# A change to a kernel

A Trainium2 kernel in raw Bass. Each change is traced through the code before it is run; then its result is given, and at the end why.

## The inputs

From the reference program:

~~~python
D_MODEL = 1024
BATCH = 1
SEQ = 1024
DEPTH = 1
N_MIXERS = 2
MLA_HEADS = 16
Q_LORA = 384
KV_LORA = 256
QK_NOPE = 64
QK_ROPE = 32
V_HEAD = 64
ROPE_THETA = 10000.0
Q_BLOCK = 128
MLA_IN = Q_LORA + KV_LORA + QK_ROPE
POOL_WINDOWS = (2, 4, 8, 16)
POOL_GROUPS = len(POOL_WINDOWS)
POOL_GROUP_DIM = D_MODEL // POOL_GROUPS
MOE_GROUPS = 4
EXPERTS_PER_GROUP = 8
N_EXPERTS = MOE_GROUPS * EXPERTS_PER_GROUP
MOE_TOP_K = 2
EXPERT_FF = D_MODEL // 4
DN_ALPHA = (2.0 * DEPTH) ** 0.25
DN_BETA = (8.0 * DEPTH) ** -0.25
LN_EPS = 1e-5
RMS_EPS = 1e-6
N_MLA_LAYERS = (DEPTH + N_MIXERS - 1) // N_MIXERS
N_POOL_LAYERS = DEPTH // N_MIXERS
kernel_name = 'hybrid_mla_pool_hmoe_deepnorm_adaln'
_drawn_inputs = setup_inputs
def setup_inputs(seed: int = 0) -> dict:
    key = jax.random.key(seed)
    ks = jax.random.split(key, 24)
    f32 = jnp.float32
    def nrm(k, shape, scale):
        return jax.random.normal(k, shape, f32) * scale
    offsets = jax.random.randint(ks[2], (BATCH, 1), 0, 1024, dtype=jnp.int32)
    positions = (offsets + jnp.arange(SEQ, dtype=jnp.int32)[None, :]).astype(jnp.int32)
    return {
        'x': nrm(ks[0], (BATCH, SEQ, D_MODEL), 1.0),
        'c': nrm(ks[1], (BATCH, D_MODEL), 1.0),
        'positions': positions,
        'w_mod': nrm(ks[3], (DEPTH, D_MODEL, 6 * D_MODEL), 0.5 * D_MODEL ** -0.5),
        'b_mod': nrm(ks[4], (DEPTH, 6 * D_MODEL), 0.01),
        'ln_g': 1.0 + nrm(ks[5], (DEPTH, 2, D_MODEL), 0.02),
        'ln_b': nrm(ks[6], (DEPTH, 2, D_MODEL), 0.01),
        'w_in': nrm(ks[7], (N_MLA_LAYERS, D_MODEL, MLA_IN), D_MODEL ** -0.5),
        'q_norm_g': 1.0 + nrm(ks[8], (N_MLA_LAYERS, Q_LORA), 0.02),
        'kv_norm_g': 1.0 + nrm(ks[9], (N_MLA_LAYERS, KV_LORA), 0.02),
        'w_uq': nrm(ks[10], (N_MLA_LAYERS, Q_LORA, MLA_HEADS * (QK_NOPE + QK_ROPE)), Q_LORA ** -0.5),
        'w_ukv': nrm(ks[11], (N_MLA_LAYERS, KV_LORA, MLA_HEADS * (QK_NOPE + V_HEAD)), KV_LORA ** -0.5),
        'w_o': nrm(ks[12], (N_MLA_LAYERS, MLA_HEADS * V_HEAD, D_MODEL), DN_BETA * (MLA_HEADS * V_HEAD) ** -0.5),
        'w_pool': nrm(ks[13], (N_POOL_LAYERS, POOL_GROUPS, POOL_GROUP_DIM, POOL_GROUP_DIM), DN_BETA * POOL_GROUP_DIM ** -0.5),
        'pool_scale': 1.0 + nrm(ks[14], (N_POOL_LAYERS, D_MODEL), 0.1),
        'w_group_router': nrm(ks[15], (DEPTH, D_MODEL, MOE_GROUPS), D_MODEL ** -0.5),
        'b_group_router': nrm(ks[16], (DEPTH, MOE_GROUPS), 0.01),
        'w_expert_router': nrm(ks[17], (DEPTH, D_MODEL, N_EXPERTS), D_MODEL ** -0.5),
        'b_expert_router': nrm(ks[18], (DEPTH, N_EXPERTS), 0.01),
        'w_gate': nrm(ks[19], (DEPTH, N_EXPERTS, D_MODEL, EXPERT_FF), D_MODEL ** -0.5),
        'w_up': nrm(ks[20], (DEPTH, N_EXPERTS, D_MODEL, EXPERT_FF), D_MODEL ** -0.5),
        'w_down': nrm(ks[21], (DEPTH, N_EXPERTS, EXPERT_FF, D_MODEL), DN_BETA * EXPERT_FF ** -0.5),
    }
def setup_inputs(seed=0):
    import zlib
    import numpy as np
    out = dict(_drawn_inputs(seed))
    spreads = {}
    factors = {'b_mod': 4.036,
     'ln_b': 3.02,
     'q_norm_g': 8.0,
     'kv_norm_g': 6.839,
     'b_group_router': 7.327,
     'b_expert_router': 5.462}
    for name, (base, spread) in spreads.items():
        noise = np.random.default_rng([zlib.crc32(name.encode()), seed]).standard_normal(out[name].shape)
        drawn = base * np.exp(spread * noise) if base else spread * noise
        out[name] = __import__('jax').numpy.asarray(drawn.astype(out[name].dtype))
    for name, factor in factors.items():
        out[name] = (out[name] * factor).astype(out[name].dtype)
    return out
~~~

## The kernel

This version passes the check below. Parts that the changes do not touch are left out, as marked.

~~~python
from contextlib import ExitStack
import numpy as np
import concourse.bass as bass
from concourse import mybir
F32, F32R, BF16, I32, U32 = mybir.dt.float32, mybir.dt.float32r, mybir.dt.bfloat16, mybir.dt.int32, mybir.dt.uint32
ALU = mybir.AluOpType
ACT = mybir.ActivationFunctionType
AX = mybir.AxisListType
P = 128
D = 1024
S = 1024
T = S // P
KD = D // P
H = 16
QL, KVL, NOPE, ROPE, VH = 384, 256, 64, 32, 64
HR = ROPE // 2
ZW = QL + KVL + ROPE
QH = NOPE + ROPE
KVH = NOPE + VH
# ... lines 20 to 25 left out
SCALE = float(QH) ** -0.5
# ... lines 27 to 35 left out
def build_trunk(nc, x, c, positions, w_mod, b_mod, ln_g, ln_b, w_in, q_norm_g, kv_norm_g, w_uq, w_ukv, w_o,
# ... lines 37 to 41 left out
    with ctx:
        def sb(name, shape, dt=F32):
            return ctx.enter_context(nc.sbuf_tensor(name, shape, dt))
        def sem(name):
            return ctx.enter_context(nc.semaphore(name))
        PS = ctx.enter_context(nc.psum_tensor("banks", [P, 8, 512], F32))
# ... lines 48 to 53 left out
        def parts_at(name, region_name, word, shape):
            return nc.alloc_sbuf_tensor_at(name, shape, F32R, offset=start_of[region_name] + 4 * word)
        reg_x = region("reg_x", T * D)
        reg_h = region("reg_h", T * D)
        reg_mod = region("reg_mod", 6 * D)
        reg_up = region("reg_up", 3 * H * QH + 2 * H * KVH)
        reg_lat = region("reg_lat", 5 * D)
        reg_work = region("reg_work", 11264)
        reg_klo = region("reg_klo", 2 * S)
        x_tok = reg_x[:].rearrange("p (t d) -> p t d", t=T)
        wo_sb = reg_x[:].rearrange("p (k d) -> p k d", k=KD)
        hT = reg_h[:].rearrange("p (k s) -> p k s", k=KD)
# ... lines 66 to 74 stand in the diff
        def work(n):
            at[0] += n
            assert at[0] <= 11264
# ... lines 78 to 99 stand in the diff
        work(2 * D)
        oT_hi = [parts_at(f"oT_hi{i}", "reg_work", i * D, [P, KD, P]) for i in range(2)]
        oT_lo = [parts_at(f"oT_lo{i}", "reg_mod", i * D, [P, KD, P]) for i in range(2)]
        wo_hi = parts_at("wo_hi", "reg_up", 0, [P, KD, D])
        wo_lo = parts_at("wo_lo", "reg_x", 0, [P, KD, D])
        h2T = work(D).rearrange("p (k q) -> p k q", k=KD)
        xs = [work(D) for _ in range(2)]
        g2p = work(D)
        r_buf = [work(D) for _ in range(2)]
        h2 = [work(D) for _ in range(2)]
# ... lines 110 to 133 left out
        ident = sb("ident", [P, P])
# ... lines 135 to 144 left out
        c_act = sb("c_act", [P, KD])
        mod_cols = sb("mod_cols", [P, 2 * KD])
        qg_col = sb("qg_col", [P, 3])
# ... lines 148 to 150 left out
        ang = sb("ang", [P, T, HR])
        turns = sb("turns", [P, T, HR])
        cos_t = sb("cos_t", [P, T, HR])
        sin_t = sb("sin_t", [P, T, HR])
# ... lines 155 to 215 left out
        ld_mod = [sem(f"ld_mod{i}") for i in range(MOD_BUFS)]
# ... lines 217 to 219 left out
        ld_up = sem("ld_up")
# ... lines 221 to 226 left out
        z_out = sem("z_out")
# ... lines 228 to 232 left out
        znT_out = sem("znT_out")
        ang_done = sem("ang_done")
        trig_done = sem("trig_done")
        krot_done = sem("krot_done")
        krT_done = sem("krT_done")
        krT_out = sem("krT_out")
        krT_lo = sem("krT_lo")
        lo_out = sem("lo_out")
        wo_split = sem("wo_split")
        wo_rest = sem("wo_rest")
# ... lines 243 to 249 stand in the diff
        inv_done = sem("inv_done")
# ... lines 251 to 253 left out
        o_out = sem("o_out")
# ... lines 255 to 303 left out
        ld_y = [sem(f"ld_y{i}") for i in range(T)]
# ... lines 305 to 311 stand in the diff
        shift_done = sem("shift_done")
        norm_done = sem("norm_done")
        scaled = sem("scaled")
        vec = sem("vec")
# ... lines 316 to 322 stand in the diff
            with nc.allow_non_contiguous_dma(reason="a vector of 1024 elements"):
                sp.dma_start(c_col[:], c.rearrange("o (k p) -> p (o k)", p=P)).then_inc(ld_c, 16)
            x_t = x[0].rearrange("(t p) d -> p t d", p=P)
            wm = w_mod[0].rearrange("(k p) n -> p k n", p=P)
            def load_mod(n):
# ... lines 328 to 334 stand in the diff
            sp.dma_start(acc[0:1, 0:2 * D], b_mod[:, 0:2 * D]).then_inc(ld_bmod[0], 16)
# ... lines 336 to 344 left out
            with nc.allow_non_contiguous_dma(reason="two vectors of at most 1024 elements"):
                sp.dma_start(qg_col[:], q_norm_g.rearrange("o (k p) -> p (o k)", p=P)).then_inc(ld_small, 16)
# ... lines 347 to 349 left out
            sp.dma_start(b_rt[:, 0:G], b_gr.broadcast_to([P, G])).then_inc(ld_small, 16)
# ... lines 351 to 361 stand in the diff
            for t in range(T):
                if t == 0:
                    sp.wait_ge(o_done, H * T)
# ... lines 365 to 376 left out
            def load_gate_up(e, b):
                for w, at0 in ((w_gate, 0), (w_up, FF)):
                    sp.dma_start(wgu[b][:, :, at0:at0 + FF],
                                 w[0, bass.ds(e, 1)].rearrange("o (p k) n -> p (o k) n", p=P)).then_inc(ld_gu[b], 16)
            def load_down(e, b):
                sp.dma_start(wdn[b], w_down[0, bass.ds(e, 1)].rearrange("o (p k) n -> p (o k) n", p=P)).then_inc(ld_dn[b], 16)
# ... lines 383 to 407 left out
            for t in range(T):
                for a, dst in ((0, ya), (1, yb)):
                    sp.dma_start(dst[t], y_rows[a * S + t * P:a * S + (t + 1) * P, :]).then_inc(ld_y[t], 16)
# ... lines 411 to 415 left out
        def _(pe):
            def mm(o, a, b, start, stop):
                return nc.tensor.matmul(o, a, b, start=start, stop=stop, skip_group_check=True)
# ... lines 419 to 436 left out
            def z_tile(t):
                b = 2 * (t % 2)
                if t >= 2:
                    pe.wait_ge(z_out, t - 1)
                for lo, hi in ((0, 512), (512, ZW)):
                    for k in range(KD):
                        ins = mm(PS[:, b + lo // 512, 0:hi - lo], hT[:, k, t * P:(t + 1) * P],
                                 win_sb[:, k, lo:hi], k == 0, k == KD - 1)
                ins.then_inc(z_done, 1)
            def zn_tile(t):
# ... lines 447 to 452 stand in the diff
                ins.then_inc(znT_done, 1)
# ... lines 454 to 460 left out
            def mm_parts(o, a_hi, a_lo, b_hi, b_lo, start, stop):
                mm(o, a_hi, b_hi, start, False)
                mm(o, a_hi, b_lo, False, False)
                return mm(o, a_lo, b_hi, False, stop)
            def project(m, hn, hp):
                bank = proj_bank(hn, m)
                if isinstance(hn, int) and hn == 0:
# ... lines 468 to 514 stand in the diff
                ins.then_inc(s_done, 1)
            def turn(h, i):
                pe.wait_ge(exp_done, h * T + (i + 1))
                for g in range(1 if i < 4 else 2):
                    n = group_at(i) + g
                    if not (isinstance(h, int) and h == 0 and n < 2):
                        pe.wait_ge(pT_out, h * 12 + (n - 1))
                    for k in range(4 * g, min(4 * g + 4, i + 1)):
                        ins = nc.tensor.transpose(PS[:, 4 + n % 2, (k % 4) * P:(k % 4 + 1) * P],
                                                  probs[i % 2][:, k * P:(k + 1) * P], ident[:])
# ... lines 525 to 532 left out
            def mod_row(m):
                sec, half = (2, 4, 3, 5)[m // 2], m % 2
# ... lines 535 to 538 left out
                mm(PS[:, 6, :], ones[:], acc[:, sec * D + half * 512:sec * D + half * 512 + 512], True, True).then_inc(bc_done, 1)
            def turn_o(t):
                pe.wait_ge(o_out, (H - 1) * T + t + 1)
                for half in range(2):
                    if t >= 1:
                        pe.wait_ge(oT_rest, 2 * t - 1 + half)
                    for k in range(4):
                        ins = nc.tensor.transpose(PS[:, half, k * P:(k + 1) * P],
                                                  o_tok[:, t, (half * 4 + k) * P:(half * 4 + k + 1) * P], ident[:])
# ... lines 548 to 557 stand in the diff
                    if i >= 1:
                        turn(h, i - 1)
                    elif not first:
                        turn(h - 1, T - 1)
                    if i >= 2:
# ... lines 563 to 575 stand in the diff
            head(0, 0, True, True)
            with pe.Fori(0, (H - 2) // 2) as hh:
                for q in range(2):
                    head(hh * 2 + (1 + q), 1 - q, False, True)
            head(H - 1, 1, False, False)
            pe.wait_ge(exp_done, (H - 1) * T + T - 1)
            turn_o(0)
            turn(H - 1, T - 1)
            values(H - 1, 1, T - 2)
            values(H - 1, 1, T - 1)
            pe.wait_ge(wo_rest, KD)
            def out_proj(t, half):
# ... lines 588 to 591 left out
                cols = slice(half * 512, (half + 1) * 512)
# ... lines 593 to 633 left out
            mm(PS[0:1, 5, 0:P], te_col[:], ident[:], True, True).then_inc(te_turned, 1)
# ... lines 635 to 690 left out
        def _(act):
            act.wait_ge(ld_c, 16)
            nc.scalar.activation(c_act[:], c_col[:], ACT.Silu).then_inc(c_ready, 1)
            act.wait_ge(cols_out, 1)
            for g in range(16):
                half, k = g // KD, g % KD
                act.wait_ge(xT_done, g + 1)
                nc.scalar.activation(hT[:, k, half * 512:(half + 1) * 512], PS[:, 4 + g % 4, :], ACT.Identity,
# ... lines 699 to 705 stand in the diff
                nc.scalar.activation(sq_junk, zs[t % 2][:, 0:QL], ACT.Square, scale=QL ** -0.5, accum_out=ms[:, t, 0:1]).then_inc(ms_done, 1)
                act.wait_ge(ms_done, 2 * t + 1)
                nc.scalar.activation(sq_junk[:, 0:KVL], zs[t % 2][:, QL:QL + KVL], ACT.Square, scale=KVL ** -0.5,
                                     accum_out=ms[:, t, 1:2]).then_inc(ms_done, 1)
                act.wait_ge(ms_done, 2 * t + 2)
                nc.scalar.activation(rms[:, t, :], ms[:, t, :], ACT.Sqrt, bias=eps_rms[:]).then_inc(rms_done, 1)
# ... lines 712 to 735 stand in the diff
                if not (isinstance(h, int) and h == 0 and i < 2):
                    act.wait_ge(pT_done, h * 12 + (group_at(i - 2) + (1 if 0 <= i - 2 < 4 else 2)))
                b, w = 2 * (i % 2), (i + 1) * P
                at0 = score_start(i)
                nc.scalar.activation(probs[i % 2][:, 0:w], PS[:, b:b + 2, :].rearrange("p a n -> p (a n)")[:, at0:at0 + w], ACT.Exp,
# ... lines 741 to 765 stand in the diff
            with act.Fori(0, (H - 2) // 2) as hh:
                for q in range(2):
                    head(hh * 2 + (1 + q), 1 - q, True)
            head(H - 1, 1, False)
            act.wait_ge(s_done, H * T)
            def oT_copy(t):
                if t >= 2:
                    act.wait_ge(yo_done, t - 1)
                for half in range(2):
                    act.wait_ge(oT_done, 2 * t + half + 1)
                    nc.scalar.activation(oT_hi[t % 2][:, half * 4:half * 4 + 4, :],
                                         PS[:, half, :].rearrange("p (k q) -> p k q", k=4), ACT.Copy).then_inc(oT_out, 1)
            def h2T_copy(t):
                act.wait_ge(std_in, t + 1)
                nc.scalar.activation(std[:, t:t + 1], mv[:, t, 1:2], ACT.Sqrt, bias=eps_ln[:]).then_inc(std_done, 1)
                for half in range(2):
# ... lines 782 to 784 left out
                    nc.scalar.activation(h2T[:, half * 4:half * 4 + 4, :],
                                         PS[:, 6 + half, :].rearrange("p (k q) -> p k q", k=4), ACT.Copy).then_inc(h2T_out, 1)
# ... lines 787 to 798 left out
            def rows_out(i, b):
                act.wait_ge(xgT_done, i * 2 + (b + 1))
                nc.scalar.activation(xgT[b][:, 0:4, :], PS[:, 0, :].rearrange("p (k q) -> p k q", k=4), ACT.Copy).then_inc(xgT_outA, 1)
# ... lines 802 to 812 left out
            for t in range(T):
# ... lines 814 to 816 left out
                nc.scalar.activation(ya[t], ya[t], ACT.Identity, bias=shift[:, t:t + 1],
                                     scale=rstd[:, T + t:T + t + 1]).then_inc(norm_done, 1)
        @block.vector
        def _(dve):
            links = [0]
            def then(ins):
                links[0] += 1
                ins.then_inc(vec, 1)
                dve.wait_ge(vec, links[0])
# ... lines 826 to 833 left out
            def mod_step(n):
                sec, k = n // KD, n % KD
                a = acc[:, sec * 2 * D:(sec + 1) * 2 * D]
# ... lines 837 to 843 stand in the diff
            dve.wait_ge(cols_done, 1)
# ... lines 845 to 849 left out
            then(dve_.tensor_tensor(ang[:], pos_f[:].unsqueeze(2).broadcast_to([P, T, HR]),
                                    freq[:].unsqueeze(1).broadcast_to([P, T, HR]), ALU.mult))
            then(dve_.tensor_scalar(turns[:], ang[:], float(1.0 / TWO_PI), ROUND, ALU.mult, ALU.add))
            then(dve_.tensor_scalar(turns[:], turns[:], -ROUND, None, ALU.add))
            for part in (TWO_PI_HI, TWO_PI_MID, TWO_PI_LO):
                then(dve_.scalar_tensor_tensor(out=ang[:], in0=turns[:], scalar=-part, in1=ang[:], op0=ALU.mult, op1=ALU.add))
            then(dve_.tensor_scalar(turns[:], ang[:], float(np.pi / 2), None, ALU.add))
            then(dve_.tensor_scalar(cos_t[:], turns[:], float(np.pi), -TWO_PI, ALU.is_gt, ALU.mult))
# ... lines 858 to 863 stand in the diff
                    dve.wait_ge(znT_done, t - 1)
# ... lines 865 to 867 left out
                dve_.tensor_copy(zs[t % 2][:, 0:QL + KVL], z_flat[:, 0:QL + KVL]).then_inc(z_out, 1)
# ... lines 869 to 874 left out
                then(dve_.reciprocal(rrms[:, t, :], rms[:, t, :]))
# ... lines 876 to 883 stand in the diff
                dve_.tensor_reduce(neg_max[:, i:i + 1], PS[:, b:b + 2, :].rearrange("p a n -> p (a n)")[:, at0:at0 + w], AX.X, ALU.max,
                                   negate=True).then_inc(max_done, 1)
            def turned(h, i):
                for g in range(1 if i < 4 else 2):
                    n = group_at(i) + g
                    dve.wait_ge(pT_done, h * 12 + (n + 1))
                    if g == 0 and not (isinstance(h, int) and h == 0 and i < 2):
                        dve.wait_ge(o_done, h * T + (i - 1))
# ... lines 892 to 907 stand in the diff
                dve.wait_ge(o_done, h * T + (i + 1))
                dve.wait_ge(inv_done, h * T + (i + 1))
                dve_.tensor_scalar(o_tok[:, i, bass.ds(h * VH, VH)], PS[:, 7, 0:VH], inv_sum[:, i:i + 1], None,
                                   ALU.mult).then_inc(o_out, 1)
            def mod_row(m):
                half = slice((m % 2) * 512, (m % 2) * 512 + 512)
# ... lines 914 to 922 left out
                elif m < 6:
# ... lines 924 to 926 left out
                    ins = dve_.tensor_scalar(g2p[:, half], src, 1.0, None, ALU.add)
# ... lines 928 to 937 stand in the diff
                    elif not first:
                        turned(h - 1, T - 1)
                    if i >= 2:
                        finish(h, hp, i - 2)
                    elif not first:
                        finish(h - 1, 1 - hp, T - 2 + i)
# ... lines 944 to 955 stand in the diff
                    head(hh * 2 + (1 + q), 1 - q, False, True)
            def oT_rests(t):
                for half in range(2):
                    ks = slice(half * 4, half * 4 + 4)
# ... lines 960 to 962 left out
                    dve_.tensor_tensor(oT_lo[t % 2][:, ks, :], PS[:, half, :].rearrange("p (k q) -> p k q", k=4),
                                       oT_hi[t % 2][:, ks, :].bitcast(F32), ALU.subtract).then_inc(oT_rest, 1)
# ... lines 965 to 1023 left out
            dve_.tensor_tensor(e_dif[:], e_top[:, :, 1], e_top[:, :, 0], ALU.subtract).then_inc(rt_exp_in, 1)
# ... lines 1025 to 1070 left out
            for n in range(0, TOPK * T, 4):
                a, ts = n // T, slice(n % T, n % T + 4)
                dve_.tensor_tensor(hot_in[:, a, ts, :], iota_row[:].unsqueeze(1).broadcast_to([P, 4, P]),
                                   slot_in[:, a, ts].unsqueeze(2).broadcast_to([P, 4, P]), ALU.is_equal).then_inc(hot_done, 1)
# ... lines 1075 to 1098 left out
            def result_out(i, b):
                dve.wait_ge(ye_done, i * 2 + (b + 1))
                dve.wait_ge(y_free, i * 2 + (b + 1))
                dve_.scalar_tensor_tensor(out=y_e[b], in0=PS[:, 6:8, :].rearrange("p a n -> p (a n)"),
                                          scalar=slot_w[:, bass.ds(i * 2 + b, 1)], in1=g2p, op0=ALU.mult, op1=ALU.mult).then_inc(ye_out, 1)
# ... lines 1104 to 1145 left out
        def _(pool):
            links = [0]
            def then(ins):
                links[0] += 1
                ins.then_inc(pol, 1)
                pool.wait_ge(pol, links[0])
            g_ = nc.gpsimd
# ... lines 1153 to 1166 left out
            then(g_.iota(row_id[:], [[P, TOPK * T]], base=1, channel_multiplier=1, allow_small_or_imprecise_dtypes=True))
            for r in range(HR):
                ins = g_.memset(freq[:, r:r + 1], float(inv_freq[r]))
            then(ins)
            pool.sem_inc(consts, 1)
            pool.wait_ge(trig_done, 1)
            pool.wait_ge(z_out, T)
            x1, x2 = k_rope[:, :, 0:HR], k_rope[:, :, HR:ROPE]
            g_.tensor_tensor(rope_k[:, 0], x1, cos_t[:], ALU.mult)
# ... lines 1176 to 1195 stand in the diff
            for t in range(T):
                pool.wait_ge(h2_done, t + 1)
                pool.wait_ge(oT_done, 2 * t + 2)
                then(g_.tensor_tensor(xa[:, t, :], r_buf[t % 2], Ga, ALU.mult))
                g_.tensor_tensor(xa[:, t, :], xa[:, t, :], Ba, ALU.add).then_inc(xa_done, 1)
# ... lines 1201 to 1208 left out
            def gather(b):
                g_.indirect_dma_start(xg[b], None, h2_rows, bass.IndirectOffsetOnAxis(idx_now[b][:, 0:1], 0),
                                      bounds_check=S - 1, oob_is_err=False).then_inc(gathered[b], 16)
            def scatter(i, c, ahead):
# ... lines 1213 to 1216 left out
                g_.tensor_copy(dst_now[b][:], dst_u[:, bass.ds(n, 1)]).then_inc(idx_set, 1)
# ... lines 1218 to 1223 left out
                g_.indirect_dma_start(y_rows, bass.IndirectOffsetOnAxis(dst_now[b][:, 0:1], 0), y_e[b], None,
                                      bounds_check=TOPK * S - 1, oob_is_err=False).then_inc(y_stored[b], 16)
# ... lines 1226 to 1230 left out
            g_.tensor_copy(idx_now[1][:], idx_u[:, 1:2]).then_inc(idx_set, 1)
# ... lines 1232 to 1247 left out
            def add_bias(t):
                pool.wait_ge(scaled, t + 1)
                g_.tensor_tensor(yb[t], ya[t], lnb2, ALU.add).then_inc(out_done, 1)
            pool.wait_ge(ld_ln2, 32)
            for t in range(POOL_ADDS - 1, T, POOL_ADDS):
                pool.wait_ge(ld_y[t], 32)
                g_.tensor_tensor(ya[t], ya[t], yb[t], ALU.add).then_inc(added, 1)
                for u in range(max(0, t - 3), t - 1):
                    add_bias(u)
# ... lines 1257 to 1263 stand in the diff
    return sum(1 if j < 4 else 2 for j in range(i)) if i >= 0 else -sum(1 if j % T < 4 else 2 for j in range(i, 0))
_INS = ["x", "c", "positions", "w_mod", "b_mod", "ln_g", "ln_b", "w_in", "q_norm_g", "kv_norm_g", "w_uq", "w_ukv", "w_o",
# ... lines 1266 to 1279 left out
~~~

## The check

Each version is built for the chip and then run in the instruction-level simulator with its race detector on. The run must end, and the outputs must be finite and agree with the reference within bounds. A version can fail by a data race, a semaphore race, a deadlock, NaN or inf, wrong values, a read of memory that it has not written, or a refusal by the build. The simulator fills memory that was never written with NaN and refuses most reads of bytes that still belong to an earlier tile.

## Change 1, to the kernel above

~~~diff
--- before.py
+++ after.py
@@ -66,9 +66,13 @@
         o_tok = reg_h[:].rearrange("p (t d) -> p t d", t=T)
         xa = o_tok
         acc = reg_mod[:]
-        wuq_sb = reg_up[:, 0:3 * H * QH].rearrange("p (k n) -> p k n", k=3)
+        qlat_lo = parts_at("qlat_lo", "reg_up", 0, [P, 3, S])
+        wq_raw = reg_up[:, 3 * S:3 * S + 3 * P].rearrange("p (k n) -> p k n", k=3)
+        wq_hi = parts_at("wq_hi", "reg_up", 3 * S + 3 * P, [P, 3, P])
+        wq_lo = parts_at("wq_lo", "reg_up", 3 * S + 6 * P, [P, 3, P])
+        assert 3 * S + 9 * P <= 3 * H * QH
         wukv_sb = reg_up[:, 3 * H * QH:].rearrange("p (k n) -> p k n", k=2)
-        qlatT = reg_lat[:, 0:3 * D].rearrange("p (k s) -> p k s", k=3)
+        qlat_hi = parts_at("qlat_hi", "reg_lat", 0, [P, 3, S])
         kvlatT = reg_lat[:, 3 * D:5 * D].rearrange("p (k s) -> p k s", k=2)
         g1p, A2, B2, Ga, Ba = (reg_lat[:, i * D:(i + 1) * D] for i in range(5))
         at = [0]
@@ -78,22 +82,28 @@
             return reg_work[:, at[0] - n:at[0]]
         win_sb = work(KD * ZW).rearrange("p (k n) -> p k n", k=KD)
         MOD_BUFS = 4
-        mod_w = [reg_up[:, i * 2 * D:(i + 1) * 2 * D] for i in range(MOD_BUFS)]
         zs = [work(ZW) for _ in range(2)]
         sq_junk = work(QL)
         k_rope = work(T * ROPE).rearrange("p (t r) -> p t r", t=T)
-        k_rot = work(T * ROPE).rearrange("p (t r) -> p t r", t=T)
+        k_rot = work(T * 2 * ROPE).rearrange("p (t r) -> p t r", t=T)
         rope_k = work(4 * T * HR).rearrange("p (a t r) -> p a t r", a=4, t=T)
+        late_buf = work(2 * D)
+        turn_tab = work(T * 2 * ROPE).rearrange("p (t r) -> p t r", t=T)
+        def mod_w(n):
+            b = n % MOD_BUFS
+            if n >= KD and b < 2:
+                return reg_klo[:] if b == 0 else late_buf
+            return reg_up[:, b * 2 * D:(b + 1) * 2 * D]
         at[0] = 0
         work(4 * S)
         kT_hi = [parts_at(f"kT_hi{i}", "reg_work", i * S, [P, S]) for i in range(2)]
         qT_hi = [parts_at(f"qT_hi{i}", "reg_work", (2 + i) * S, [P, S]) for i in range(2)]
         kT_lo = [parts_at(f"kT_lo{i}", "reg_klo", i * S, [P, S]) for i in range(2)]
         qT_lo = [parts_at(f"qT_lo{i}", "reg_mod", i * S, [P, S]) for i in range(2)]
+        qT_full = [reg_mod[:, i * S:(i + 1) * S] for i in range(2)]
         v_h = [work(T * VH).rearrange("p (t d) -> p t d", t=T) for _ in range(2)]
         k_h = work(T * NOPE).rearrange("p (t d) -> p t d", t=T)
-        q_h = work(T * QH).rearrange("p (t d) -> p t d", t=T)
-        rope_tmp = work(4 * T * HR).rearrange("p (a t r) -> p a t r", a=4, t=T)
+        q_turn = work(S)
         probs = [work(S) for _ in range(2)]
         pT = [work(S).rearrange("p (b q) -> p b q", b=T) for _ in range(2)]
         at[0] = 0
@@ -243,7 +253,15 @@
         oT_rest = sem("oT_rest")
         proj_done = sem("proj_done")
         proj_out = sem("proj_out")
-        q_rot = sem("q_rot")
+        ld_wq = sem("ld_wq")
+        wq_split = sem("wq_split")
+        wq_rest = sem("wq_rest")
+        zlo_out = sem("zlo_out")
+        tab_turned = sem("tab_turned")
+        tab_out = sem("tab_out")
+        q_turned = sem("q_turned")
+        q_split = sem("q_split")
+        q_rest = sem("q_rest")
         s_done = sem("s_done")
         max_done = sem("max_done")
         exp_done = sem("exp_done")
@@ -305,7 +323,6 @@
         added = sem("added")
         out_done = sem("out_done")
         stored = sem("stored")
-        rot_half = sem("rot_half")
         k_turn = sem("k_turn")
         idx_seen = sem("idx_seen")
         y_free = sem("y_free")
@@ -316,7 +333,7 @@
         pol = sem("pol")
         block = ctx.enter_context(nc.Block())
         MOD_STEPS = 3 * KD
-        PROJ = 8
+        PROJ = 6
         POOL_ADDS = 2
         @block.sync
         def _(sp):
@@ -328,7 +345,7 @@
                 if n >= MOD_BUFS:
                     sp.wait_ge(mod_done, n - MOD_BUFS + 1)
                 sec, k = n // KD, n % KD
-                sp.dma_start(mod_w[n % MOD_BUFS], wm[:, k, sec * 2 * D:(sec + 1) * 2 * D]).then_inc(ld_mod[n % MOD_BUFS], 16)
+                sp.dma_start(mod_w(n), wm[:, k, sec * 2 * D:(sec + 1) * 2 * D]).then_inc(ld_mod[n % MOD_BUFS], 16)
             for n in range(2):
                 load_mod(n)
             sp.wait_ge(acc_zero, 1)
@@ -351,11 +368,19 @@
             sp.dma_start(b_rt[:, G:], b_er.broadcast_to([P, E])).then_inc(ld_small, 16)
             for n in range(KD, MOD_STEPS):
                 load_mod(n)
+            uq = w_uq[0].rearrange("(k p) n -> p k n", p=P)
+            def load_wq(at0):
+                sp.dma_start(wq_raw[:, :, 0:QH], uq[:, :, bass.ds(at0, QH)]).then_inc(ld_wq, 16)
+                sp.dma_start(wq_raw[:, :, QH:QH + HR], uq[:, :, bass.ds(at0 + (NOPE + HR), HR)]).then_inc(ld_wq, 16)
+                sp.dma_start(wq_raw[:, :, QH + HR:P], uq[:, :, bass.ds(at0 + NOPE, HR)]).then_inc(ld_wq, 16)
+            load_wq(0)
             sp.wait_ge(mod_done, MOD_STEPS)
-            sp.dma_start(wuq_sb, w_uq[0].rearrange("(k p) n -> p k n", p=P)).then_inc(ld_up, 16)
             sp.dma_start(wukv_sb, w_ukv[0].rearrange("(k p) n -> p k n", p=P)).then_inc(ld_up, 16)
             sp.wait_ge(xT_done, 16)
             sp.dma_start(wo_sb, w_o[0].rearrange("(k p) n -> p k n", p=P)).then_inc(ld_wo, 16)
+            with sp.Fori(0, H - 1) as i:
+                sp.wait_ge(wq_rest, i + 1)
+                load_wq(i * QH + QH)
             sp.wait_ge(proj_done, H * PROJ)
             sp.dma_start(Ga, ln_g[0, 0:1, :].broadcast_to([P, D])).then_inc(ld_ln, 16)
             sp.dma_start(Ba, ln_b[0, 0:1, :].broadcast_to([P, D])).then_inc(ld_ln, 16)
@@ -447,6 +472,7 @@
                 pe.wait_ge(zn_done, t + 1)
                 if t >= 1:
                     pe.wait_ge(znT_out, t)
+                    pe.wait_ge(zlo_out, t)
                 for j in range(5):
                     bank, off = (4, j) if j < 3 else (5, j - 3)
                     ins = nc.tensor.transpose(PS[:, bank, off * P:(off + 1) * P], zs[t % 2][:, j * P:(j + 1) * P], ident[:])
@@ -468,47 +494,52 @@
                     if m < 2:
                         pe.wait_ge(znT_out, 4 + 4 * m)
                     if m == 2:
-                        pe.wait_ge(z_out, T)
+                        pe.wait_ge(wq_rest, 1)
+                        pe.wait_ge(zlo_out, T)
                     if m >= 4:
-                        pe.wait_ge(proj_out, m - 1 if m < 6 else m - 3)
+                        pe.wait_ge(proj_out, m - 3)
+                elif m == 0:
+                    pe.wait_ge(proj_out, hn * 4)
+                    pe.wait_ge(lo_out, hn * 2)
+                elif m < 3:
+                    pe.wait_ge(proj_out, hn * 4 + m)
+                    if m == 2:
+                        pe.wait_ge(wq_rest, hn + 1)
+                elif m < 5:
+                    pe.wait_ge(q_turned, hn * 2 + (m - 2))
                 else:
-                    pe.wait_ge(proj_out, hn * PROJ + m)
-                    if m == 0 or m > 4:
-                        pe.wait_ge(lo_out, hn * 4 + max(m - 4, 0))
+                    pe.wait_ge(proj_out, hn * 4 + 3)
+                    pe.wait_ge(lo_out, hn * 2 + 1)
                 half = m % 2
+                cols = slice(half * 512, (half + 1) * 512)
                 if m < 2:
-                    for t in range(4):
-                        for k in range(3):
-                            ins = mm(PS[:, bank, t * QH:(t + 1) * QH], qlatT[:, k, (half * 4 + t) * P:(half * 4 + t + 1) * P],
-                                     wuq_sb[:, k, bass.ds(hn * QH, QH)], k == 0, k == 2)
-                elif m < 4:
                     for t in range(4):
                         for k in range(2):
                             ins = mm(PS[:, bank, t * KVH:(t + 1) * KVH], kvlatT[:, k, (half * 4 + t) * P:(half * 4 + t + 1) * P],
                                      wukv_sb[:, k, bass.ds(hn * KVH, KVH)], k == 0, k == 1)
-                elif m < 6:
+                elif m < 4:
+                    for k in range(3):
+                        ins = mm_parts(PS[:, bank, :], wq_hi[:, k, :], wq_lo[:, k, :], qlat_hi[:, k, cols], qlat_lo[:, k, cols],
+                                       k == 0, k == 2)
+                else:
                     pe.sem_inc(k_turn, 1)
                     for t in range(4):
                         ins = nc.tensor.transpose(PS[0:NOPE, bank, t * P:(t + 1) * P], k_h[:, half * 4 + t, :], ident[:])
-                else:
-                    if m == 6:
-                        pe.wait_ge(q_rot, hn + 1)
-                    for t in range(4):
-                        ins = nc.tensor.transpose(PS[0:QH, bank, t * P:(t + 1) * P], q_h[:, half * 4 + t, :], ident[:])
                 ins.then_inc(proj_done, 1)
             def scores(h, hp, i):
                 b, w = 2 * (i % 2), (i + 1) * P
                 if not (isinstance(h, int) and h == 0 and i < 2):
                     pe.wait_ge(exp_done, h * T + (i - 1))
                 if i == 0:
-                    pe.wait_ge(lo_out, h * 4 + 4)
+                    pe.wait_ge(lo_out, h * 2 + 2)
+                    pe.wait_ge(q_rest, h * 2 + 2)
                 qs = slice(i * P, (i + 1) * P)
                 at0, lo = score_start(i), 0
                 while lo < w:
                     bank, off = b + (at0 + lo) // 512, (at0 + lo) % 512
                     hi = min(w, lo + 512 - off)
-                    mm_parts(PS[:, bank, off:off + hi - lo], qT_hi[hp][0:QH, qs], qT_lo[hp][0:QH, qs],
-                             kT_hi[hp][0:QH, lo:hi], kT_lo[hp][0:QH, lo:hi], True, hi < w)
+                    mm_parts(PS[:, bank, off:off + hi - lo], qT_hi[hp][:, qs], qT_lo[hp][:, qs],
+                             kT_hi[hp][:, lo:hi], kT_lo[hp][:, lo:hi], True, hi < w)
                     if hi == w:
                         ins = mm(PS[:, bank, off + hi - lo - P:off + hi - lo], ident_bf[:], causal_bf[:], False, True)
                     lo = hi
@@ -548,10 +579,8 @@
                     ins.then_inc(oT_done, 1)
             def head(h, hp, first, nxt):
                 for i in range(T):
-                    if nxt and i == 7:
-                        project(i, h + 1, 1 - hp)
                     scores(h, hp, i)
-                    if nxt and i < 7:
+                    if nxt and i < PROJ:
                         project(i, h + 1, 1 - hp)
                     if not nxt:
                         mod_row(i)
@@ -563,13 +592,19 @@
                         values(h, hp, i - 2)
                     elif not first:
                         values(h - 1, 1 - hp, T - 2 + i)
-            pe.wait_ge(ld_up, 32)
+            pe.wait_ge(ld_up, 16)
             project(0, 0, 0)
             zn_tile(T - 1)
+            pe.wait_ge(trig_done, 1)
+            pe.wait_ge(z_out, T)
+            for half in range(2):
+                for t in range(4):
+                    ins = nc.tensor.transpose(PS[0:2 * ROPE, 2 + half, t * P:(t + 1) * P], turn_tab[:, half * 4 + t, :], ident[:])
+            ins.then_inc(tab_turned, 1)
             pe.wait_ge(krot_done, 1)
             for half in range(2):
                 for t in range(4):
-                    ins = nc.tensor.transpose(PS[0:ROPE, half, t * P:(t + 1) * P], k_rot[:, half * 4 + t, :], ident[:])
+                    ins = nc.tensor.transpose(PS[0:2 * ROPE, half, t * P:(t + 1) * P], k_rot[:, half * 4 + t, :], ident[:])
             ins.then_inc(krT_done, 1)
             for m in range(1, PROJ):
                 project(m, 0, 0)
@@ -699,7 +734,10 @@
                                      bias=mod_cols[:, k:k + 1], scale=mod_cols[:, KD + k:KD + k + 1]).then_inc(xT_out, 1)
             act.wait_ge(ang_done, 1)
             nc.scalar.activation(sin_t[:], ang[:], ACT.Sin)
-            nc.scalar.activation(cos_t[:], turns[:], ACT.Sin).then_inc(trig_done, 1)
+            nc.scalar.activation(cos_t[:], turns[:], ACT.Sin)
+            for at0, angle, sign in ((0, turns, 1.0), (HR, turns, 1.0), (2 * HR, ang, -1.0), (3 * HR, ang, 1.0)):
+                ins = nc.scalar.activation(turn_tab[:, :, at0:at0 + HR], angle[:], ACT.Sin, scale=sign)
+            ins.then_inc(trig_done, 1)
             act.wait_ge(ld_small, 16 * 6)
             for t in range(T):
                 act.wait_ge(z_out, t + 1)
@@ -712,24 +750,27 @@
                 act.wait_ge(znT_done, t + 1)
                 for j in range(5):
                     src = PS[:, 4, j * P:(j + 1) * P] if j < 3 else PS[:, 5, (j - 3) * P:(j - 2) * P]
-                    dst = qlatT[:, j, t * P:(t + 1) * P] if j < 3 else kvlatT[:, j - 3, t * P:(t + 1) * P]
+                    dst = qlat_hi[:, j, t * P:(t + 1) * P] if j < 3 else kvlatT[:, j - 3, t * P:(t + 1) * P]
                     gw = qg_col[:, j:j + 1] if j < 3 else kvg_col[:, j - 3:j - 2]
                     ins = nc.scalar.activation(dst, src, ACT.Copy, scale=gw)
                 ins.then_inc(znT_out, 1)
+            def split_wq(n):
+                act.wait_ge(ld_wq, n * 48 + 48)
+                nc.scalar.activation(wq_hi[:], wq_raw, ACT.Copy).then_inc(wq_split, 1)
             def copy_out(m, hn, hp):
+                half, bank = m % 2, proj_bank(hn, m)
+                ts, cols = slice(half * 4, half * 4 + 4), slice(half * 512, (half + 1) * 512)
+                if m in (2, 3):
+                    act.wait_ge(q_turned, hn * 2 + (m - 1))
+                    nc.scalar.activation(qT_hi[hp][:, cols], qT_full[hp][:, cols], ACT.Copy).then_inc(q_split, 1)
+                    return
                 act.wait_ge(proj_done, hn * PROJ + (m + 1))
-                half, bank = m % 2, proj_bank(hn, m)
-                ts = slice(half * 4, half * 4 + 4)
                 if m < 2:
-                    ins = nc.scalar.activation(q_h[:, ts, :], PS[:, bank, 0:4 * QH].rearrange("p (t d) -> p t d", t=4), ACT.Copy)
-                elif m < 4:
                     src = PS[:, bank, :].rearrange("p (t d) -> p t d", t=4)
                     nc.scalar.activation(k_h[:, ts, :], src[:, :, 0:NOPE], ACT.Copy)
                     ins = nc.scalar.activation(v_h[hp][:, ts, :], src[:, :, NOPE:], ACT.Copy)
-                elif m < 6:
-                    ins = nc.scalar.activation(kT_hi[hp][0:NOPE, half * 512:(half + 1) * 512], PS[0:NOPE, bank, :], ACT.Copy)
                 else:
-                    ins = nc.scalar.activation(qT_hi[hp][0:QH, half * 512:(half + 1) * 512], PS[0:QH, bank, :], ACT.Copy, scale=SCALE)
+                    ins = nc.scalar.activation(kT_hi[hp][0:NOPE, cols], PS[0:NOPE, bank, :], ACT.Copy)
                 ins.then_inc(proj_out, 1)
             def softmax(h, hp, i):
                 act.wait_ge(max_done, h * T + (i + 1))
@@ -741,25 +782,33 @@
                                      bias=neg_max[:, i:i + 1], accum_out=row_sum[:, hp * T + i:hp * T + i + 1]).then_inc(exp_done, 1)
             def head(h, hp, nxt):
                 for i in range(T):
-                    if nxt and i >= 4:
+                    if nxt and 4 <= i < PROJ:
                         copy_out(i, h + 1, 1 - hp)
                     softmax(h, hp, i)
+                    if nxt and i == 0:
+                        split_wq(h + 1)
                     if nxt and i < 4:
                         copy_out(i, h + 1, 1 - hp)
                     if not nxt:
                         if i == 0:
                             act.wait_ge(ld_wo, 16)
                         nc.scalar.activation(wo_hi[:, i, :], wo_sb[:, i, :], ACT.Copy).then_inc(wo_split, 1)
+            split_wq(0)
+            act.wait_ge(tab_turned, 1)
+            for half in range(2):
+                cols = slice(half * 512, (half + 1) * 512)
+                ins = nc.scalar.activation(q_turn[NOPE:P, cols], PS[0:2 * ROPE, 2 + half, :], ACT.Copy, scale=SCALE)
+            ins.then_inc(tab_out, 1)
             copy_out(0, 0, 0)
             act.wait_ge(krT_done, 1)
             for half in range(2):
                 cols = slice(half * 512, (half + 1) * 512)
-                nc.scalar.activation(kT_hi[0][NOPE:QH, cols], PS[0:ROPE, half, :], ACT.Copy)
-                ins = nc.scalar.activation(probs[0][NOPE:QH, cols], PS[0:ROPE, half, :], ACT.Copy)
+                nc.scalar.activation(kT_hi[0][NOPE:P, cols], PS[0:2 * ROPE, half, :], ACT.Copy)
+                ins = nc.scalar.activation(probs[0][NOPE:P, cols], PS[0:2 * ROPE, half, :], ACT.Copy)
             ins.then_inc(krT_out, 1)
             for m in range(1, PROJ):
                 copy_out(m, 0, 0)
-            nc.scalar.activation(kT_hi[1][NOPE:QH, :], probs[0][NOPE:QH, :], ACT.Copy).then_inc(krT_out, 1)
+            nc.scalar.activation(kT_hi[1][NOPE:P, :], probs[0][NOPE:P, :], ACT.Copy).then_inc(krT_out, 1)
             act.wait_ge(krT_out, 2)
             act.wait_ge(krT_lo, 1)
             head(0, 0, True)
@@ -837,7 +886,7 @@
                 dve.wait_ge(ld_mod[n % MOD_BUFS], 16 * (n // MOD_BUFS + 1))
                 if n >= 1:
                     dve.wait_ge(mod_done, n)
-                dve_.scalar_tensor_tensor(out=a, in0=mod_w[n % MOD_BUFS], scalar=c_act[:, k:k + 1], in1=a,
+                dve_.scalar_tensor_tensor(out=a, in0=mod_w(n), scalar=c_act[:, k:k + 1], in1=a,
                                           op0=ALU.mult, op1=ALU.add).then_inc(mod_done, 1)
             for n in range(KD):
                 mod_step(n)
@@ -858,6 +907,13 @@
             then(dve_.tensor_tensor(turns[:], turns[:], cos_t[:], ALU.add))
             then(dve_.tensor_scalar(turns[:], turns[:], PI_F, -PI_F, ALU.min, ALU.max))
             dve_.tensor_scalar(ang[:], ang[:], PI_F, -PI_F, ALU.min, ALU.max).then_inc(ang_done, 1)
+            def latent_rest(t):
+                dve.wait_ge(znT_out, t + 1)
+                cols = slice(t * P, (t + 1) * P)
+                for j in range(3):
+                    ins = dve_.scalar_tensor_tensor(out=qlat_lo[:, j, cols], in0=PS[:, 4, j * P:(j + 1) * P], scalar=qg_col[:, j:j + 1],
+                                                    in1=qlat_hi[:, j, cols].bitcast(F32), op0=ALU.mult, op1=ALU.subtract)
+                ins.then_inc(zlo_out, 1)
             for t in range(T):
                 dve.wait_ge(z_done, t + 1)
                 if t >= 2:
@@ -876,8 +932,12 @@
                 dve_.tensor_scalar(zs[t % 2][:, 0:QL], zs[t % 2][:, 0:QL], rrms[:, t, 0:1], None, ALU.mult)
                 dve_.tensor_scalar(zs[t % 2][:, QL:QL + KVL], zs[t % 2][:, QL:QL + KVL], rrms[:, t, 1:2], None,
                                    ALU.mult).then_inc(zn_done, 1)
+                if t >= 1:
+                    latent_rest(t - 1)
                 for n in steps[1:]:
                     mod_step(n)
+            latent_rest(T - 1)
+            then(dve_.memset(q_turn[0:NOPE, :], SCALE))
             def row_max(h, i):
                 dve.wait_ge(s_done, h * T + (i + 1))
                 b, w, at0 = 2 * (i % 2), (i + 1) * P, score_start(i)
@@ -892,16 +952,15 @@
                     k0, k1 = 4 * g, min(4 * g + 4, i + 1)
                     dve_.tensor_copy(pT[i % 2][:, k0:k1, :],
                                      PS[:, 4 + n % 2, 0:(k1 - k0) * P].rearrange("p (k q) -> p k q", k=k1 - k0)).then_inc(pT_out, 1)
+            def turn_q(m, hn, hp):
+                dve.wait_ge(proj_done, hn * PROJ + (m + 1))
+                cols = slice((m % 2) * 512, (m % 2) * 512 + 512)
+                dve_.tensor_tensor(qT_full[hp][:, cols], PS[:, proj_bank(hn, m), :], q_turn[:, cols], ALU.mult).then_inc(q_turned, 1)
             def rest(m, hn, hp):
-                dve.wait_ge(proj_out, hn * PROJ + (m + 1))
-                half, bank = m % 2, proj_bank(hn, m)
-                cols = slice(half * 512, (half + 1) * 512)
-                if m < 6:
-                    ins = dve_.tensor_tensor(kT_lo[hp][0:NOPE, cols], PS[0:NOPE, bank, :], kT_hi[hp][0:NOPE, cols].bitcast(F32), ALU.subtract)
-                else:
-                    ins = dve_.scalar_tensor_tensor(out=qT_lo[hp][0:QH, cols], in0=PS[0:QH, bank, :], scalar=SCALE,
-                                                    in1=qT_hi[hp][0:QH, cols].bitcast(F32), op0=ALU.mult, op1=ALU.subtract)
-                ins.then_inc(lo_out, 1)
+                dve.wait_ge(proj_out, hn * 4 + (m - 1))
+                cols = slice((m % 2) * 512, (m % 2) * 512 + 512)
+                dve_.tensor_tensor(kT_lo[hp][0:NOPE, cols], PS[0:NOPE, proj_bank(hn, m), :], kT_hi[hp][0:NOPE, cols].bitcast(F32),
+                                   ALU.subtract).then_inc(lo_out, 1)
             def finish(h, hp, i):
                 dve.wait_ge(exp_done, h * T + (i + 1))
                 dve_.reciprocal(inv_sum[:, i:i + 1], row_sum[:, hp * T + i:hp * T + i + 1]).then_inc(inv_done, 1)
@@ -928,10 +987,10 @@
                 ins.then_inc(bc_out, 1)
             def head(h, hp, first, nxt):
                 for i in range(T):
-                    if nxt and i == 7:
-                        rest(7, h + 1, 1 - hp)
                     row_max(h, i)
-                    if nxt and 4 <= i < 7:
+                    if nxt and 2 <= i < 4:
+                        turn_q(i, h + 1, 1 - hp)
+                    if nxt and 4 <= i < PROJ:
                         rest(i, h + 1, 1 - hp)
                     if i >= 1:
                         turned(h, i - 1)
@@ -944,12 +1003,15 @@
                     if not nxt:
                         mod_row(i)
             dve.wait_ge(krT_out, 1)
-            dve_.tensor_tensor(kT_lo[0][NOPE:QH, :], probs[0][NOPE:QH, :], kT_hi[0][NOPE:QH, :].bitcast(F32),
+            dve_.tensor_tensor(kT_lo[0][NOPE:P, :], probs[0][NOPE:P, :], kT_hi[0][NOPE:P, :].bitcast(F32),
                                ALU.subtract).then_inc(krT_lo, 1)
-            for m in range(4, PROJ):
-                rest(m, 0, 0)
+            dve.wait_ge(tab_out, 1)
+            turn_q(2, 0, 0)
+            turn_q(3, 0, 0)
+            rest(4, 0, 0)
+            rest(5, 0, 0)
             dve.wait_ge(krT_lo, 1)
-            dve_.tensor_copy(kT_lo[1][NOPE:QH, :], kT_lo[0][NOPE:QH, :].bitcast(F32)).then_inc(krT_lo, 1)
+            dve_.tensor_copy(kT_lo[1][NOPE:P, :], kT_lo[0][NOPE:P, :].bitcast(F32)).then_inc(krT_lo, 1)
             head(0, 0, True, True)
             with dve.Fori(0, (H - 2) // 2) as hh:
                 for q in range(2):
@@ -1176,20 +1238,19 @@
             g_.tensor_tensor(rope_k[:, 1], x2, sin_t[:], ALU.mult)
             g_.tensor_tensor(rope_k[:, 2], x1, sin_t[:], ALU.mult)
             then(g_.tensor_tensor(rope_k[:, 3], x2, cos_t[:], ALU.mult))
-            g_.tensor_tensor(k_rot[:, :, 0:HR], rope_k[:, 0], rope_k[:, 1], ALU.subtract)
-            g_.tensor_tensor(k_rot[:, :, HR:ROPE], rope_k[:, 2], rope_k[:, 3], ALU.add).then_inc(krot_done, 1)
-            def rotate(h):
-                pool.wait_ge(proj_out, h * PROJ + 2)
-                q1, q2 = q_h[:, :, NOPE:NOPE + HR], q_h[:, :, NOPE + HR:QH]
-                g_.tensor_tensor(rope_tmp[:, 0], q1, cos_t[:], ALU.mult)
-                g_.tensor_tensor(rope_tmp[:, 1], q2, sin_t[:], ALU.mult)
-                g_.tensor_tensor(rope_tmp[:, 2], q1, sin_t[:], ALU.mult)
-                g_.tensor_tensor(rope_tmp[:, 3], q2, cos_t[:], ALU.mult).then_inc(rot_half, 1)
-                pool.wait_ge(rot_half, h + 1)
-                g_.tensor_tensor(q1, rope_tmp[:, 0], rope_tmp[:, 1], ALU.subtract)
-                g_.tensor_tensor(q2, rope_tmp[:, 2], rope_tmp[:, 3], ALU.add).then_inc(q_rot, 1)
-            with pool.Fori(0, H) as h:
-                rotate(h)
+            for at0 in (0, ROPE):
+                g_.tensor_tensor(k_rot[:, :, at0:at0 + HR], rope_k[:, 0], rope_k[:, 1], ALU.subtract)
+                ins = g_.tensor_tensor(k_rot[:, :, at0 + HR:at0 + ROPE], rope_k[:, 2], rope_k[:, 3], ALU.add)
+            ins.then_inc(krot_done, 1)
+            with pool.Fori(0, H // 2) as hh:
+                for hp in range(2):
+                    pool.wait_ge(wq_split, hh * 2 + (hp + 1))
+                    g_.tensor_tensor(wq_lo[:], wq_raw, wq_hi[:].bitcast(F32), ALU.subtract).then_inc(wq_rest, 1)
+                    for half in range(2):
+                        pool.wait_ge(q_split, hh * 4 + (2 * hp + half + 1))
+                        cols = slice(half * 512, (half + 1) * 512)
+                        g_.tensor_tensor(qT_lo[hp][:, cols], qT_full[hp][:, cols], qT_hi[hp][:, cols].bitcast(F32),
+                                         ALU.subtract).then_inc(q_rest, 1)
             for k in range(KD):
                 pool.wait_ge(wo_split, k + 1)
                 g_.tensor_tensor(wo_lo[:, k, :], wo_sb[:, k, :], wo_hi[:, k, :].bitcast(F32), ALU.subtract).then_inc(wo_rest, 1)
@@ -1257,7 +1318,7 @@
             for u in range(T - 2, T):
                 add_bias(u)
 def proj_bank(h, m):
-    return (6, 7, 2, 3)[m % 4] if isinstance(h, int) and h == 0 else 6
+    return (6, 7, 4, 5)[m % 4] if isinstance(h, int) and h == 0 else 6
 def score_start(i):
     return P if i == 4 else 0
 def group_at(i):
~~~

### Trace

1. Hunks in order.
 - Layout: `wuq_sb` gives way to `qlat_lo`, `wq_raw`, `wq_hi`, `wq_lo` in `reg_up`; `qlat_hi` replaces `qlatT`.
 - `mod_w(n)` sends late steps to `reg_klo` and `late_buf`; `k_rot` widens; `turn_tab`, `q_turn`, `qT_full` appear.
 - Semaphores: nine in, `q_rot` and `rot_half` out; `PROJ` 8 to 6.
 - SP: `load_wq`, one `ld_up` DMA, a Fori of reloads.
 - PE: `zlo_out` wait, new `project` order, 128-row scores, transposes of `turn_tab`.
 - ACT: signed sines, `split_wq`, `copy_out` on `q_split`, wider `krT` copies.
 - DVE: `latent_rest`, memset of `q_turn`, `turn_q`, new `rest`.
 - Pool: doubled `k_rot`, `wq_lo`, `qT_lo`. `proj_bank` for head 0 becomes 6,7,4,5.

2. Space in `reg_work`, in words. First layout: `win_sb` 0–5376, `zs` to 6720, `sq_junk` 7104, `k_rope` 7360, `k_rot` 7872, `rope_k` 8384, `late_buf` 10432, `turn_tab` 10944. Second: `v_h` to 5120, `k_h` 5632, `q_turn` 6656, `probs` 8704, `pT` 10752. Both stay below 11264.

3. `reg_up`: `qlat_lo` 0–3072, `wq_raw` –3456, `wq_hi` –3840, `wq_lo` –4224. Mod buffer 2 starts at 4096, so can Pool's `wq_lo` write hit words that `mod_step(22)` still reads? Pool waits `wq_split` 1, which ACT issues after `znT_done` 8. PE's `zn_tile(T - 1)` follows `pe.wait_ge(ld_up, 16)`, and that DMA follows `sp.wait_ge(mod_done, MOD_STEPS)`. Every mod read is over by then.

4. The early `load_wq(0)` writes words 3072–3456, inside buffer 1. From n=8 that buffer moves to `late_buf`, so its last user is n=5; `load_mod(23)` has already waited `mod_done` 20. `qlat_lo` likewise trails n=4 and n=5. For the moved buffers, n=12 into `reg_klo` waits `mod_done` 9, so n=8 has been consumed; n=21 into `late_buf` waits 18, past n=17. The count 16*(n//4+1) still matches.

5. Latent tiles. Could the `zlo_out` wait close a cycle? For t=1, DVE emits `zn_done` 2, then `latent_rest(0)` waits `znT_out` 1, fed by `zn_tile(0)`, which needs only `zn_done` 1. For t=7, `latent_rest(6)` needs `zn_tile(6)`; the printed tail leaves only tile 7 after `ld_up`, though the interleaving loop is left out. DVE has finished the mod steps, `wukv` loads, PE proceeds to tile 7 with `zlo_out` 7, and `latent_rest(7)` follows. Bank 4 is read by ACT first, by DVE after `znT_out`, and rewritten by PE after `zlo_out`: no collision, which matters because the Trainium skill's PSUM page makes two engines on one bank and quadrant an error.

6. Start-up banks. The table transposes use 2 and 3, after `z_out` 8; `k_rot` uses 0 and 1. Head-0 projections: m=0 bank 6, m=1 bank 7, m=2 bank 4, m=3 bank 5, m=4 bank 6 after `proj_out` 1, m=5 bank 7 after `proj_out` 2. m=2 waits `zlo_out` 8, which also implies ACT left bank 5. Scores of head 0 wait `q_rest` 2, behind `q_split`, `q_turned` and `tab_out`, so banks 2 and 3 are drained.

7. `q_turn` lies over both `zs` buffers. The DVE memset of rows 0–63 follows `znT_out` 8, hence all PE transposes and ACT squares. ACT's rows 64–127 follow `tab_turned`, issued on PE after `zn_tile(7)`. `turn_q` waits `tab_out`, while `then` completed the memset. All 128 rows are written before the read.

8. Start-up cycle test. ACT `copy_out(2)` waits `q_turned` 1; DVE needs `krT_out` 1, `tab_out` and `proj_done` 3; PE m=2 needs `wq_rest` 1; Pool needs `krot_done` work and `wq_split` 1. ACT has already issued `split_wq(0)`, the table copy and the `krT` copy. No member waits on a later one. `rest(4)` waits `proj_out` 3 and `rest(5)` waits 4, matching increments from m=0,1,4,5.

9. Middle head h=5 preparing 6. m=0 waits `proj_out` 24 and `lo_out` 12; m=1 25; m=2 26 and `wq_rest` 7; m=3 `q_turned` 13; m=4 14; m=5 `proj_out` 27 and `lo_out` 13. Each is the reader of bank 6's previous contents, so bank 6 is free each time. `split_wq(6)` sits after `softmax(5, 0)`; its `max_done` follows scores issued after head 5's projections on PE, where the skill has matmuls complete in order, so `wq_hi` is no longer read. Pool's `wq_lo` comes behind that split.

10. Do the reloads starve? SP's trip i waits `wq_rest` i+1 and loads head i+1; ACT then waits 48*(i+1)+48, the total of all three DMAs of that head, and no later DMA starts before Pool consumed `wq_raw`. Last trip i=14 loads head 15. Pool's final trip waits `wq_split` 16 and `q_split` 31, 32; ACT produces two per head.

11. `qT_full` and `qT_lo` share addresses. DVE writes, ACT copies to `qT_hi` and increments `q_split`, Pool subtracts in place, PE scores after `q_rest` h*2+2. The next write to the same half, two heads later, follows `proj_done` issued after those scores. Same-address elementwise overwrite leaves no shifted overlap.

12. Values. Weight columns are nope, r1, r2, r2, r1; the table is 1, cos, cos, −sin, sin, all times `SCALE`; K rows are nope, k1, k2, k1, k2. The sum is k1(r1 cos − r2 sin) + k2(r2 cos + r1 sin), the rotation. `qlat_lo` repeats the same `qg_col` product before subtracting `qlat_hi`. Rows 64–127 of `kT_hi` and `kT_lo` are filled for both buffers, the second copies preceding head 1's `lo_out` 4 wait.

13. Legality and tail. `latent_rest` and `turn_q` take one PSUM input each; Pool touches only SBUF. `wo_hi` overwrites `reg_up` only in the last head after its softmax, past all projections. SP's `proj_done` target is 96 = 16*6. Left-out `mod_row` waits cannot be read.

14. Forecast: no fault is found. The riskiest access is Pool's `wq_lo` write crossing word 4096 into mod buffer 2, closed by `sp.wait_ge(mod_done, MOD_STEPS)` ahead of the `ld_up` DMA. The version should pass.

Verdict before the run: it passes the check (chance of passing: 85 in 100).

### Result

The version failed with a data race.

~~~text
RaceCondition: Single-core race (core 0)
WRITE(reg_work) without proper synchronization with prior op READ(reg_work) which is PE instruction #462, but this WRITE is only synchronized with PE instructions through #453.
Prior Instruction I-1085 :  PE Matmult wait:S[o_out]>=R[PE_tmp_1082] out=[dt.float32@banks_set+3584:[[4096, 128], [1, 64]]] in=[dt.float32@reg_work_set+4096:[[11264, 128], [1, 64]], dt.float32@reg_work_set+8704:[[11264, 128], [1, 128]]] start_tensor_calc=True stop_tensor_calc=False tile_size=(128, 128) tile_position=(0, 0) 
Current Instruction I-2975 : ACT Activation out=[dt.float32@reg_work_set+4096:[[11264, 128], [1, 256]]] in=[dt.float32@banks_set+3136:[[4096, 128], [128, 4], [1, 64]], 0, 1, 0] func=ActivationFunctionType.Copy  update:S[proj_out]++1
  F
~~~

## Trying a fix

ACT I-2975 copies bank 6 (offset 3136 is 3072+64) into `v_h[0]` at word 4096: `copy_out` for m=0. PE #462 reads that tile with `pT[0]` into bank 7: `values(h - 1, 0, 6)`, run in odd head h at i=0. PE issues it after `project(0, h + 1, ...)`, and `values(h - 1, 0, 7)` after `project(1, ...)`, so waiting for the projection covers neither reader. Dropping the token-major q projections moved the v copies from m=2,3 to m=0,1, two slots earlier; m=1 has the same slip. A repair can put both values calls first. An ACT wait on `o_done` h*T would deadlock: PE's `project(1)` needs `proj_out` from `copy_out(0)` before that values call. Running the six parts in slots 2 to 7 on PE, ACT and DVE orders every copy.

~~~diff
--- before.py
+++ after.py
@@ -581,6 +581,6 @@
                 for i in range(T):
                     scores(h, hp, i)
-                    if nxt and i < PROJ:
-                        project(i, h + 1, 1 - hp)
+                    if nxt and i >= 2:
+                        project(i - 2, h + 1, 1 - hp)
                     if not nxt:
                         mod_row(i)
@@ -783,11 +783,11 @@
             def head(h, hp, nxt):
                 for i in range(T):
-                    if nxt and 4 <= i < PROJ:
-                        copy_out(i, h + 1, 1 - hp)
+                    if nxt and i >= 6:
+                        copy_out(i - 2, h + 1, 1 - hp)
                     softmax(h, hp, i)
                     if nxt and i == 0:
                         split_wq(h + 1)
-                    if nxt and i < 4:
-                        copy_out(i, h + 1, 1 - hp)
+                    if nxt and 2 <= i < 6:
+                        copy_out(i - 2, h + 1, 1 - hp)
                     if not nxt:
                         if i == 0:
@@ -989,8 +989,8 @@
                 for i in range(T):
                     row_max(h, i)
-                    if nxt and 2 <= i < 4:
-                        turn_q(i, h + 1, 1 - hp)
-                    if nxt and 4 <= i < PROJ:
-                        rest(i, h + 1, 1 - hp)
+                    if nxt and 4 <= i < 6:
+                        turn_q(i - 2, h + 1, 1 - hp)
+                    if nxt and i >= 6:
+                        rest(i - 2, h + 1, 1 - hp)
                     if i >= 1:
                         turned(h, i - 1)
~~~

The m=0 projection now follows `values(h - 1, 1 - hp, 7)` on PE, so its `proj_done` orders both v copies after the old readers. Semaphore totals, banks and parity stay as they were, and no space is added. The new risk is a wait cycle across the shifted slots; tracing m=4 and m=5 around softmax 6 and 7 finds none. A second race hidden behind the first is the remaining doubt, since the run stopped early. Chance of passing: 85 in 100.

The patched version passed the check.

The pass bears out the slot order and shows no second fault behind the first; the patched version was not run on a chip. The patch cures the fault for both V copies and both buffers. It gives up the room that the change had left after m=5, which now shares the last score tile. The body of `values` is left out, so naming its call rests on the message's operands. No hunk was tested alone.

## Why change 1 failed

The rule comes from the code and the message: a buffer's rewrite by another engine needs a wait that implies its last read. In the kernel before the change V was projected at i=2 and 3, after both reads in PE order, and the printed `copy_out` had no wait of its own for the readers of V. The PSUM page of the Trainium skill has matmuls complete in program order, so `proj_done` implied those reads.

A chip is exposed too: no wait orders the copy after those reads, so the last rows of head h-1 can use V of head h+1. Neither version was run on a chip, so wrong output there was not observed.

The trace in hindsight. Step 9 is true in what it says but stopped short. It recounted the waits of m=0 to 5 and concluded "Each is the reader of bank 6's previous contents, so bank 6 is free each time". That covers the PSUM source only. It did not ask whether the SBUF destinations in `copy_out` were free as well.

No step visited the reuse of `v_h`; step 2 merely placed it. With h=5, `copy_out(0, 6, 0)` writes `v_h[0]` after `proj_done` 37, while `values(4, 0, 6)` is issued later on PE. ACT's preceding `softmax(5, 0)` does not wait for those values either.

Step 14 therefore ranked the wrong access as riskiest, and its forecast of a pass is false. The patched version keeps the waits that step 9 counted and moves only the slots in which they stand.

To carry over. When a change renumbers the stages of a software pipeline, recheck each reused destination of the moved stages: its write must be ordered, directly or through a chain of waits and program order, after the last read of what the buffer held before (here, two heads back). A free PSUM bank does not show that.
